# A change to a kernel

A Trainium2 kernel in Tile. Each change is traced through the code before it is run; then its result is given, and at the end why.

## The inputs

From the reference program:

~~~python
D_MODEL = 1024
BATCH = 1
SEQ = 512
DEPTH = 2
WINDOWS = (128, 512, 2048)
DILATIONS = (1, 4, 16)
N_GROUPS = 3
HEADS_PER_GROUP = 8
HEAD_DIM = 128
N_ATTN_HEADS = N_GROUPS * HEADS_PER_GROUP
ATTN_OUT_WIDTH = HEADS_PER_GROUP * HEAD_DIM
QKV_WIDTH = N_GROUPS * 3 * HEADS_PER_GROUP * HEAD_DIM
NUM_BUCKETS = 32
MAX_DISTANCE = 2048
LRU_WIDTH = D_MODEL
LRU_BLOCKS = 4
LRU_BLOCK_WIDTH = LRU_WIDTH // LRU_BLOCKS
LRU_CONV_WIDTH = 4
LRU_C = 8.0
D_FF = 3 * D_MODEL
FFN_CONV_WIDTH = 3
RMS_EPS = 1e-6
NEG_INF = -1e30
N_ATTN_LAYERS = (DEPTH + 1) // 2
N_LRU_LAYERS = DEPTH // 2
kernel_name = "hybrid_dilated_attn_rglru_convffn"
_drawn_inputs = setup_inputs
def setup_inputs(seed: int = 0) -> dict:
    key = jax.random.key(seed)
    ks = jax.random.split(key, 32)
    f32 = jnp.float32
    nrm = lambda k, shape, s: jax.random.normal(k, shape, f32) * s
    gain = lambda k: 1.0 + 0.05 * jax.random.normal(k, (DEPTH, D_MODEL), f32)
    a_target = jax.random.uniform(ks[20], (N_LRU_LAYERS, LRU_WIDTH), f32, 0.9, 0.999)
    p = a_target ** (1.0 / LRU_C)
    lam = jnp.log(p) - jnp.log1p(-p)
    return {
        "x": nrm(ks[0], (BATCH, SEQ, D_MODEL), 1.0),
        "norm_mix_pre": gain(ks[1]),
        "norm_mix_post": gain(ks[2]),
        "norm_ffn_pre": gain(ks[3]),
        "norm_ffn_post": gain(ks[4]),
        "rel_bias": nrm(ks[5], (NUM_BUCKETS, N_ATTN_HEADS), 0.5),
        "attn_w_qkv": nrm(ks[6], (N_ATTN_LAYERS, D_MODEL, QKV_WIDTH), D_MODEL ** -0.5),
        "attn_w_o": nrm(ks[7], (N_ATTN_LAYERS, ATTN_OUT_WIDTH, D_MODEL), ATTN_OUT_WIDTH ** -0.5),
        "lru_w_in": nrm(ks[8], (N_LRU_LAYERS, D_MODEL, 2 * LRU_WIDTH), D_MODEL ** -0.5),
        "lru_conv_w": nrm(ks[9], (N_LRU_LAYERS, LRU_CONV_WIDTH, LRU_WIDTH), LRU_CONV_WIDTH ** -0.5),
        "lru_conv_b": nrm(ks[10], (N_LRU_LAYERS, LRU_WIDTH), 0.02),
        "lru_ga_w": nrm(ks[11], (N_LRU_LAYERS, LRU_BLOCKS, LRU_BLOCK_WIDTH, LRU_BLOCK_WIDTH), LRU_BLOCK_WIDTH ** -0.5),
        "lru_ga_b": nrm(ks[12], (N_LRU_LAYERS, LRU_BLOCKS, LRU_BLOCK_WIDTH), 0.02),
        "lru_gx_w": nrm(ks[13], (N_LRU_LAYERS, LRU_BLOCKS, LRU_BLOCK_WIDTH, LRU_BLOCK_WIDTH), LRU_BLOCK_WIDTH ** -0.5),
        "lru_gx_b": nrm(ks[14], (N_LRU_LAYERS, LRU_BLOCKS, LRU_BLOCK_WIDTH), 0.02),
        "lru_lambda": lam,
        "lru_w_out": nrm(ks[15], (N_LRU_LAYERS, LRU_WIDTH, D_MODEL), LRU_WIDTH ** -0.5),
        "ffn_w_up": nrm(ks[16], (DEPTH, D_MODEL, 2 * D_FF), D_MODEL ** -0.5),
        "ffn_conv_w": nrm(ks[17], (DEPTH, FFN_CONV_WIDTH, 2 * D_FF), FFN_CONV_WIDTH ** -0.5),
        "ffn_conv_b": nrm(ks[18], (DEPTH, 2 * D_FF), 0.02),
        "ffn_w_down": nrm(ks[19], (DEPTH, D_FF, D_MODEL), D_FF ** -0.5),
    }
def setup_inputs(seed=0):
    import zlib
    import numpy as np
    out = dict(_drawn_inputs(seed))
    spreads = {}
    factors = {'lru_ga_b': 28.589, 'lru_gx_b': 8.0}
    for name, (base, spread) in spreads.items():
        noise = np.random.default_rng([zlib.crc32(name.encode()), seed]).standard_normal(out[name].shape)
        drawn = base * np.exp(spread * noise) if base else spread * noise
        out[name] = __import__('jax').numpy.asarray(drawn.astype(out[name].dtype))
    for name, factor in factors.items():
        out[name] = (out[name] * factor).astype(out[name].dtype)
    return out
~~~

## The kernel

This version passes the check below. Parts that the changes do not touch are left out, as marked.

~~~python
import math
from contextlib import ExitStack
import numpy as np
import concourse.bass as bass
import concourse.tile as tile
from concourse import mybir
from concourse.masks import make_identity
from concourse._compat import with_exitstack
F32 = mybir.dt.float32
F32R = mybir.dt.float32r
I32 = mybir.dt.int32
AF = mybir.ActivationFunctionType
ALU = mybir.AluOpType
AX = mybir.AxisListType
P = 128
S = 512
D = 1024
KD = D // P
HEADS = 8
HD = 128
D_FF = 3 * D
EPS = 1e-6
NEG = -1e30
BUCKETS = 32
MAX_DISTANCE = 2048
SCALE = HD**-0.5
TOE = 384
W_UNITS = 8
RAW_BUFS = 3
GEN_BUFS = 29
TOE_BUFS = 2
CP_PAD = 8
WARM = 14
SHORT_ORDER = [
    ([0, 1], [0, 1, 2]), ([0], [3]), ([2, 3], [0]), ([1], [3]), ([2, 3], [1]), ([2], [2, 3]), ([3], [2, 3]),
]
LAST_ORDER = [
    ([0, 1], [0, 1, 2]), ([2], [0]), ([0], [3]), ([1], [3]), ([3], [0]), ([2, 3], [1]), ([2], [2, 3]), ([3], [2, 3]),
]
VALUE_STEPS = [("l", 1, 1), ("l", 2, 0), ("l", 2, 1), ("l", 3, 0), ("l", 3, 1), ("s", 0, 0)]
VALUE_STEPS += [("s", 0, 2), ("s", 0, 3), ("s", 1, 0), ("s", 1, 1), ("s", 1, 2), ("s", 1, 3)]
def _bucket(dist):
    max_exact = BUCKETS // 2
    d = np.maximum(dist, 1).astype(np.float64)
    large = max_exact + (
        np.log(d / max_exact) / np.log(MAX_DISTANCE / max_exact) * (BUCKETS - max_exact)
    ).astype(np.int32)
    large = np.minimum(large, BUCKETS - 1)
    return np.where(dist < max_exact, dist, large).astype(np.int32)
def _layout_constants():
    onehot = np.zeros((BUCKETS + 1, 3, TOE), np.float32)
    j = np.arange(TOE)
    n0, n1 = 255 - j, 127 - j
    rows = [
        np.where((n0 >= 0) & (n0 <= 128), _bucket(np.clip(n0, 0, 128)), BUCKETS),
        np.where((n1 >= 0) & (n1 <= 127), _bucket(np.clip(n1, 0, 127) * 4), BUCKETS),
        np.where((n1 >= 0) & (n1 <= 127) & (n1 % 4 == 0), _bucket(np.clip(n1, 0, 127) // 4 * 16), BUCKETS),
    ]
    for g in range(3):
        onehot[rows[g], g, j] = 1.0
    p = np.arange(P)
    e = np.zeros((P, 4, P), np.float32)
    for a in range(4):
        e[p, a, 32 * a + p // 4] = 1.0
    back = (p[:, None] % 32 == p[None, :] // 4).astype(np.float32)
    block = (p[:, None] // 32 == np.arange(4)[None, :]).astype(np.float32)
    res = (p[:, None] % 4 == np.arange(4)[None, :]).astype(np.float32)
    return {"c_onehot": onehot, "c_e": e, "c_back": back, "c_res": np.concatenate([res, block], 1)}
@with_exitstack
# ... lines 70 to 98 left out
):
    nc = tc.nc
    ctx.enter_context(tc.manual_schedule())
    cp = ctx.enter_context(tc.tile_pool(name="cp", bufs=1))
    twice = cp.tile([P, CP_PAD], F32, tag="pad", name="pad")
    htp = ctx.enter_context(tc.tile_pool(name="htp", bufs=1))
    wp = ctx.enter_context(tc.tile_pool(name="wp", bufs=W_UNITS))
    gp = ctx.enter_context(tc.tile_pool(name="gp", bufs=GEN_BUFS))
    sp = ctx.enter_context(tc.tile_pool(name="sp", bufs=8))
    pp = ctx.enter_context(tc.tile_pool(name="pp", bufs=8, space=bass.MemoryType.PSUM))
    dp = ctx.enter_context(tc.tile_pool(name="dp", bufs=1, space=bass.MemoryType.DRAM))
    uid = [0]
    def nm(s):
        uid[0] += 1
        return f"{s}{uid[0]}"
    def gen(dt=F32, s="g"):
        return gp.tile([P, 512], dt, tag="g", name=nm(s))
    def psum(s="ps"):
        return pp.tile([P, 512], F32, tag="ps", name=nm(s))
    def small(cols, s="s"):
        return sp.tile([P, cols], F32, tag=f"s{cols}", name=nm(s))
    mm = nc.tensor.matmul
    ident = cp.tile([P, P], F32, tag="ident", name="ident")
    make_identity(nc, ident)
    xs_sb = []
    def load_x(t, cuts=1):
        xt = htp.tile([P, D], F32, tag="x", name=nm("x"), bufs=4)
        n = D // cuts
        for i in range(cuts):
            c = slice(i * n, (i + 1) * n)
            nc.sync.dma_start(xt[:, c], x[0, t * P : (t + 1) * P, c])
        return xt
    def gains(*srcs, eng=nc.gpsimd):
        g = cp.tile([P, 2, D], F32, tag="gain", name=nm("gain"))
        for i, (src, layer) in enumerate(srcs):
            row = src[layer]
            eng.dma_start(g[:, i, :], bass.AP(tensor=row.tensor, offset=row.offset, ap=[[0, P], [1, D]]))
        return [g[:, i, :] for i in range(2)]
    def split(hi, lo, raw):
        nc.scalar.activation(hi, raw, AF.Copy)
        nc.vector.tensor_tensor(lo, raw, hi.bitcast(F32), op=ALU.subtract)
    plan = []
    state = {"dma": 0, "cv": 0, "live": 0, "next": 0, "read": 0, "hold": False}
    raws, units, pieces = {}, {}, []
    sides, first_tiles = [], []
    total = {}
    def parts_of(kind, raw):
        if kind == "feat":
            return [raw[:, :, m * P : (m + 1) * P] for m in range(2)]
        if kind == "held":
            total["held"] = raw
            return []
        if kind in ("value", "sum0", "sum"):
            return [raw[:, 2 * i : 2 * i + 2, :] for i in range(2)]
        if kind == "rows":
            return [raw[:, i : i + 1, :] for i in range(2)]
        return [raw]
    def pump(limit=2, now=False):
        for _ in range(limit):
            while not pieces and state["cv"] < state["dma"]:
                i = state["cv"]
                pieces.extend((i, j, u) for j, u in enumerate(parts_of(plan[i][0], raws.pop(i))))
                state["cv"] += 1
            if pieces and state["live"] < W_UNITS:
                i, j, raw = pieces.pop(0)
                last = not pieces
                if plan[i][0] in ("sum0", "sum"):
                    raw = added(plan[i][0], j, raw)
                    if last:
                        state["read"] += 1 + (plan[i][0] == "sum0")
                        last = False
                hi, lo = (
                    wp.tile([P] + list(raw.shape[1:]), F32R, tag=t, name=nm("w" + t)) for t in ("hi", "lo")
                )
                if i < 2 or now:
                    low_parts()
                    h = raw.shape[1] // 2
                    cuts = [(slice(None), slice(0, h)), (slice(None), slice(h, 2 * h))]
                    if raw.shape[1] == 1:
                        cuts = [(slice(None), slice(0, 1), slice(n, n + 512)) for n in (0, 512)]
                    for c in cuts:
                        split(hi[c], lo[c], raw[c])
                    state["read"] += last
                else:
                    nc.scalar.activation(hi, raw, AF.Copy)
                    low_parts()
                    late.append((i, j, lo, raw, hi, last))
                units[i, j] = (hi, lo)
                state["live"] += 1
            loads()
    late = []
    def low_parts():
        for _, _, lo, raw, hi, last in late:
            nc.vector.tensor_tensor(lo, raw, hi.bitcast(F32), op=ALU.subtract)
            state["read"] += last
        late.clear()
    def added(kind, j, raw):
        if kind == "sum0" and j == 0:
            total["sum"] = cp.tile([P, 4, 512], F32, tag="gain", name=nm("sum"))
        h = slice(2 * j, 2 * j + 2)
        part = total["sum"][:, h, :]
        nc.vector.tensor_tensor(part, total["held"][:, h, :] if kind == "sum0" else part, raw, op=ALU.add)
        return part
    def loads():
        while state["dma"] < len(plan) and state["dma"] - state["read"] < RAW_BUFS:
            load()
    def load():
        i = state["dma"]
        kind, kd, cols, srcs = plan[i]
        raw = wp.tile([P, kd, cols], F32, tag="raw", name=nm("raw"), bufs=RAW_BUFS)
        at = 0
        for src, n in srcs:
            if i < 2:
                for k in (0, 2):
                    nc.sync.dma_start(raw[:, k : k + 2, :], src[:, k : k + 2, :])
            else:
                nc.sync.dma_start(raw[:, :, at : at + n] if kd == 4 and cols == 512 else raw[:, at : at + n, :], src)
            at += n
        raws[i] = raw
        state["dma"] += 1
    def chunk():
        i = state["next"]
        state["next"] += 1
        return i
    def take(i, j):
        while (i, j) not in units:
            before = state["live"]
            pump(1, True)
            assert before != state["live"]
        if any((i, j) == key[:2] for key in late):
            low_parts()
        return units[i, j]
    def done(n=1):
        state["live"] -= n
    def side(steps, delay=1, late=False):
        sides.append([delay, steps, late])
    def tick():
        run_sides(False)
        if not state["hold"]:
            pump(1 if state["live"] >= W_UNITS - 2 else 2)
        else:
            low_parts()
            loads()
        run_sides(True)
    def run_sides(late):
        for s in list(sides):
            if s[2] != late:
                continue
            s[0] -= 1
            if s[0] <= 0:
                try:
                    s[0] = next(s[1])
                except StopIteration:
                    sides.remove(s)
    def drain():
        while sides:
            tick()
    def w_cols(w, c0):
        plan.append(("feat", KD, 256, [(w[:, c0 : c0 + 256].rearrange("(k p) c -> p k c", p=P), KD)]))
    def w_value(w, *cuts):
        for i in range(2):
            rows = w[i * 512 : (i + 1) * 512, :]
            plan.append(
                ("value", 4, 512, [(rows[:, c0 : c0 + n].rearrange("(k p) c -> p k c", p=P), n) for c0, n in cuts])
            )
    def w_quarter(kind, w, i, cuts):
        rows = w[i * 512 : (i + 1) * 512, :]
        plan.append(
            (kind, 4, 512, [(rows[:, c0 : c0 + n].rearrange("(k p) c -> p k c", p=P), n) for c0, n in cuts])
        )
    def w_rows(w, r0):
        plan.append(("rows", 2, D, [(w[r0 : r0 + 256, :].rearrange("(k p) c -> p k c", p=P), 2)]))
    PASSES = [(0, 0), (0, 1), (1, 0)]
    def mm3(dst, l, r, start, stop):
        for n, (a, b) in enumerate(PASSES):
            mm(dst, l[a], r[b], start=start and n == 0, stop=stop and n == 2)
    def rms(parts, before=None, after=None):
        ss, b, v, y, q = small(2), small(1), small(1), small(1), small(1)
        for i, h in enumerate(parts):
            junk = gen(s="junk")
            nc.scalar.activation(junk, h, AF.Square, accum_out=ss[:, i : i + 1])
            if i == 0:
                if before:
                    before()
                nc.vector.tensor_scalar(b, ss[:, 0:1], 1.0 / D, EPS, op0=ALU.mult, op1=ALU.add)
        if after:
            after()
        nc.scalar.activation(y, ss[:, 1:2], AF.Sqrt, scale=1.0 / D, bias=b)
        nc.vector.scalar_tensor_tensor(v, ss[:, 1:2], 1.0 / D, b, op0=ALU.mult, op1=ALU.add)
# ... lines 288 to 291 left out
    def root_table():
        one = small(1)
        nc.scalar.activation(one, ident[:, 0:1], AF.Sqrt)
    def halves(ap):
        return [ap[:, 0:512], ap[:, 512:1024]]
    def new_hT():
        return tuple(htp.tile([P, KD, S], F32R, tag=f"hT{i}", name=nm(f"hT{i}")) for i in range(2))
    def prenorm(t, hT, g, wait):
        xh, gh = halves(xs_sb[t]), halves(g)
        xs = [gen(s="xs") for _ in range(2)]
        def gained(i):
            nc.vector.tensor_tensor(xs[i], xh[i], gh[i], op=ALU.mult)
        y, q = rms(xh, lambda: gained(0), lambda: gained(1))
        for i in range(2):
            nc.vector.tensor_scalar(xs[i], xs[i], y, q, op0=ALU.mult, op1=ALU.mult)
        yield wait
        transposed(t, xs, hT)
    def transposed(t, xs, hT, parts=(0, 1)):
        for i in parts:
            ps = psum("tr")
            for k in range(4):
                nc.tensor.transpose(ps[:, k * P : (k + 1) * P], xs[i][:, k * P : (k + 1) * P], ident)
            ps3 = ps.rearrange("p (k c) -> p k c", k=4)
            hi = hT[0][:, 4 * i : 4 * i + 4, t * P : (t + 1) * P]
            lo = hT[1][:, 4 * i : 4 * i + 4, t * P : (t + 1) * P]
            nc.scalar.activation(hi, ps3, AF.Copy)
            nc.vector.tensor_tensor(lo, ps3, hi.bitcast(F32), op=ALU.subtract)
    def first_norm(tiles, g):
# ... lines 320 to 333 left out
        nc.vector.tensor_scalar(b, ss, -0.5 / D, -0.5 * EPS, op0=ALU.mult, op1=ALU.add)
        yield xs
        nc.vector.scalar_tensor_tensor(v, s1, -0.5 / D, b, op0=ALU.mult, op1=ALU.add)
        nc.scalar.activation(y, v, AF.Sqrt, scale=-2.0)
# ... lines 338 to 344 left out
        for j, t in enumerate(tiles):
            for i, h in enumerate(halves(xs_sb[t])):
                nc.vector.scalar_tensor_tensor(
                    xs[t][i], h, y[:, j : j + 1], halves(g)[i], op0=ALU.mult, op1=ALU.mult
                )
        yield xs
    def postnorm(t, banks, g, final):
        xh, gh = halves(xs_sb[t]), halves(g)
        u = [gen(s="post") for _ in range(2)]
        def gained(i):
            nc.vector.tensor_tensor(u[i], banks[i], gh[i], op=ALU.mult)
        y, q = rms(banks, lambda: gained(0), lambda: gained(1))
        nc.vector.tensor_tensor(y, y, q, op=ALU.mult)
        for i in range(2):
            nc.vector.scalar_tensor_tensor(xh[i], u[i], y, xh[i], op0=ALU.mult, op1=ALU.add)
            if final:
                nc.sync.dma_start(out[0, t * P : (t + 1) * P, i * 512 : (i + 1) * 512], xh[i])
    def norms(t, banks, post_g, pre_g, hT):
        state["hold"] = t >= 2
        postnorm(t, banks, post_g, hT is None)
        if hT is not None:
            yield from prenorm(t, hT, pre_g, 3 if t == 3 else 4)
        if t == 3:
            state["hold"] = False
    def feat(W, hT, dst, n0, n1):
        for k in range(KD):
            mm3(
                dst[:, n0:n1],
                [w[:, k, :] for w in W],
                [h[:, k, n0:n1] for h in hT],
                k == 0,
                k == KD - 1,
            )
    def feat_tiles(n, hT, sink, halves=False):
        if halves:
            ids = [chunk() for _ in range(n)]
            W = {}
            banks = [psum() for _ in range(2 * n)]
            for hf in range(2):
                for j in range(2 * n):
                    if not hf:
                        W[j] = take(ids[j // 2], j % 2)
                    feat(W[j], hT, banks[j], hf * 256, hf * 256 + 256)
                    if hf:
                        done()
                        sink(j, banks[j])
                    tick()
            return
        for c in range(n):
            i = chunk()
            for m in range(2):
                ps = psum()
                feat(take(i, m), hT, ps, 0, S)
                done()
                sink(2 * c + m, ps)
                tick()
    def rows_proj(nchunks, act, order, post, pre):
        A = {}
        seq = []
        for _, cs in order:
            seq += [k for c in cs for k in (2 * c, 2 * c + 1) if k not in seq]
        def prep(n):
            for k in seq[:n]:
                a = None if k in A else act(k)
                if a:
                    A[k] = a
        def run():
            return rows_run(nchunks, A, prep, seq, order, post, pre)
        return prep, run
    def rows_run(nchunks, A, prep, seq, order, post, pre):
        post_g, pre_g = gains(*[g for g in (post, pre) if g is not None])
        hT = new_hT() if pre is not None else None
        W, banks = {}, {}
        left = {}
        uses = {k: 8 for k in range(2 * nchunks)}
        root_table()
        for tiles, chunks in order:
            for c in chunks:
                if c not in W:
                    i = chunk()
                    W[c] = (i, 0), (i, 1)
                last = len(tiles) == 1
                if last:
                    prep(seq.index(2 * c) + 4)
                    loop = [[(tiles[0], i, kk) for i in range(2) for kk in range(2)]]
                else:
                    loop = [[(t, i, kk) for t in tiles for i in range(2)] for kk in range(2)]
                for n, part in enumerate(loop):
                    prep(seq.index(2 * c + n) + 3)
                    for t, i, kk in part:
                        k = 2 * c + kk
                        if t not in banks:
                            banks[t] = [psum("acc"), psum("acc")]
                            left[t] = [2 * nchunks, 2 * nchunks]
                        mm3(
                            banks[t][i],
                            [a[:, t * P : (t + 1) * P] for a in A[k]],
                            [v[:, 0, i * 512 : (i + 1) * 512] for v in take(*W[c][kk])],
                            left[t][i] == 2 * nchunks,
                            left[t][i] == 1,
                        )
                        left[t][i] -= 1
                        uses[k] -= 1
                        if not uses[k]:
                            done()
                    for t in tiles:
                        if left[t] == [0, 0]:
                            side(norms(t, banks[t], post_g, pre_g, hT))
                    tick()
        return hT
    def act_split(srcs):
        def f(k):
            if isinstance(srcs, dict) and k not in srcs:
                return None
            hi, lo = gen(F32R, "ahi"), gen(F32R, "alo")
            split(hi, lo, srcs[k])
            return hi, lo
        return f
    def columns(parts):
        n = sum(c for _, c in parts)
        st = gen(s="st")
        at = 0
        for src, c in parts:
            nc.gpsimd.dma_start(st[at : at + c, :P], src)
            at += c
        ps = psum("cols")
        nc.tensor.transpose(ps[:, :n], st[:n, :P], ident[:n, :n])
        res = cp.tile([P, n], F32, tag=f"cols{n}", name=nm("cols"), bufs=4 if n == 96 else 1)
        nc.vector.tensor_copy(res, ps[:, :n])
        return res
    ffn_cols, lru_cols = {}, []
    def feature_columns():
        v = lambda r: r.rearrange("(j p) -> j p", p=P)
        v2 = lambda r: r.rearrange("n (j p) -> (n j) p", p=P)
        cl = columns(
            [(v(lru_conv_w[0, k]), 8) for k in range(4)]
            + [(v(lru_conv_b[0]), 8), (v2(lru_ga_b[0]), 8), (v2(lru_gx_b[0]), 8), (v(lru_lambda[0]), 8)]
        )
        lam = cl[:, 56:64]
        la, z, sv, s2, qv = (small(8) for _ in range(5))
        c8 = cp.tile([P, 8], F32, tag="c8", name="c8")
        nc.vector.scalar_tensor_tensor(z, lam, -1.0, lam, op0=ALU.mult, op1=ALU.min)
        nc.scalar.activation(z, z, AF.Exp)
        nc.vector.tensor_scalar(sv, z, 2.0, None, op0=ALU.add)
        nc.vector.reciprocal(sv, sv)
        nc.vector.tensor_tensor(sv, sv, z, op=ALU.mult)
        nc.vector.tensor_tensor(s2, sv, sv, op=ALU.mult)
        nc.vector.tensor_scalar(qv, s2, 1.0 / 17.0, None, op0=ALU.mult)
        for n in (15, 13, 11, 9, 7, 5, 3):
            nc.vector.scalar_tensor_tensor(qv, qv, 1.0 / n, s2, op0=ALU.add, op1=ALU.mult)
        nc.vector.scalar_tensor_tensor(qv, qv, 1.0, sv, op0=ALU.add, op1=ALU.mult)
        nc.vector.tensor_scalar(la, lam, 0.0, 8.0, op0=ALU.min, op1=ALU.mult)
        nc.vector.scalar_tensor_tensor(c8, qv, -16.0, la, op0=ALU.mult, op1=ALU.add)
        nc.vector.tensor_scalar(cl[:, 56:64], c8, -1.0, None, op0=ALU.mult)
        nc.vector.tensor_scalar(twice, c8, 2.0, None, op0=ALU.mult)
        lru_cols.extend([cl, c8])
        yield 1
        for layer in range(2):
            cw, cb = ffn_conv_w[layer], ffn_conv_b[layer]
            ca = columns([(v(cw[0]), 48), (v(cw[1]), 48)])
            cc = columns([(v(cw[2]), 48), (v(cb), 48)])
            ffn_cols[layer] = (ca, cc)
            yield 1
    def ffn(layer, hT, post, pre):
        ca, cc = ffn_cols[layer]
        def conv(ps, j):
            u = gen(s="u")
            nc.scalar.activation(
                u, ps, AF.Identity, scale=cc[:, j : j + 1], bias=cc[:, 48 + j : 49 + j]
            )
            for d, wc in ((1, ca[:, 48 + j : 49 + j]), (2, ca[:, j : j + 1])):
                nc.vector.scalar_tensor_tensor(
                    u[:, d:], ps[:, : S - d], wc, u[:, d:], op0=ALU.mult, op1=ALU.add
                )
            return u
        gv = []
        def sink(b, ps, j):
            m = b % 2
            if b < 2:
                u = conv(ps, 2 * j + m)
                nc.scalar.activation(u, u, AF.Gelu_apprx_tanh)
                gv.append(u)
            else:
                u = conv(ps, 24 + 2 * j + m)
                nc.vector.tensor_tensor(gv[2 * j + m], gv[2 * j + m], u, op=ALU.mult)
# ... lines 530 to 532 left out
        for j in range(12):
            if j == 11:
                prep(3)
            feat_tiles(2, hT, lambda b, ps: sink(b, ps, j), j == 0)
        return run()
    def attention(hT, post, pre):
        e_sb = gen(s="e")
        back = cp.tile([P, P], F32, tag="back", name="back")
        res2 = cp.tile([P, 8], F32, tag="res", name="res")
        res, block = res2[:, 0:4], res2[:, 4:8]
        rowv = [dp.tile([8, TOE], F32, name=f"rowv{g}") for g in range(3)]
        skew = [dp.tile([8, P, TOE], F32, name=f"skew{g}") for g in range(3)]
        def biases():
            rb = cp.tile([BUCKETS + 1, 24], F32, tag="rb", name="rb")
            nc.gpsimd.memset(rb, NEG)
            nc.gpsimd.dma_start(rb[:BUCKETS, :], rel_bias)
            ohs = [gen(s="oh") for _ in range(3)]
            for g in range(3):
                nc.gpsimd.dma_start(ohs[g][: BUCKETS + 1, :TOE], c_onehot[:, g, :])
            yield 1
            for g in range(3):
                bv = gen(s="bv")
                ps = psum("bv")
                mm(ps[:8, :TOE], rb[:, g * 8 : (g + 1) * 8], ohs[g][: BUCKETS + 1, :TOE], start=True, stop=True)
                nc.vector.tensor_copy(bv[:8, :TOE], ps[:8, :TOE])
                nc.gpsimd.dma_start(rowv[g], bv[:8, :TOE])
                nc.gpsimd.dma_start(
                    skew[g],
                    bass.AP(tensor=rowv[g].tensor, offset=rowv[g].offset, ap=[[TOE, 8], [0, P], [1, TOE]]),
                )
                yield 3
            nc.gpsimd.dma_start(e_sb, c_e.rearrange("p a u -> p (a u)"))
            nc.gpsimd.dma_start(back, c_back)
            nc.gpsimd.dma_start(res2, c_res)
            yield 1
            yield from feature_columns()
        def toeplitz(dst, g, h, n):
            o = skew[g].offset + h * P * TOE + 127
            nc.gpsimd.dma_start(dst, bass.AP(tensor=skew[g].tensor, offset=o, ap=[[TOE - 1, P], [1, n]]))
        vrows = []
        st0 = cp.tile([P, 4, 2, 8], F32, tag="st0", name="st0")
        o0 = []
        def qk(ps, scale, permute):
            o = gen(s="qk")
            dst = o.rearrange("p (r u) -> p r u", r=4) if permute else o
            src = ps.rearrange("p (u r) -> p r u", r=4) if permute else ps
            if scale is not None:
                nc.scalar.activation(dst, src, AF.Copy, scale=scale)
            else:
                nc.vector.tensor_copy(dst, src)
            return o
        def values(vs):
            ids = [chunk(), chunk()]
            banks = {}
            begin = first_tiles[0] if first_tiles else None
            for t in range(4):
                if begin and t < 2:
                    begin(t)
                banks[t] = psum("v")
                for u in range(4):
                    W = take(ids[u // 2], u % 2)
                    steps = [(k, a, b) for k in (2 * u, 2 * u + 1) for a, b in PASSES]
                    if begin and t == 0:
                        steps.sort(key=lambda s: PASSES.index(s[1:]))
                    for k, a, b in steps:
                        mm(
                            banks[t],
                            hT[a][:, k, t * P : (t + 1) * P],
                            W[b][:, k % 2, :],
                            start=(k, a, b) == (0, 0, 0),
                            stop=(k, a, b) == (KD - 1, 1, 0),
                        )
                    if t == 3 and u % 2:
                        done(2)
                if begin and t == 0:
                    continue
                if begin and t == 1:
                    begin(2)
                for u in (0, 1) if begin and t == 1 else (t,):
                    o = gen(s="v")
                    nc.scalar.activation(o, banks[u], AF.Copy)
                    vs.append(o)
                tick()
        def sums(n):
            def cut(i, j, h):
                return hT[h][:, 4 * i : 4 * i + 4, j * 256 : (j + 1) * 256]
            made, run = {}, []
            terms_of = {
                3: [((1, 1), 1), ((0, 1), -1)],
                2: [((0, 0), 1)],
                4: [((1, 0), -1)],
                1: [((0, 1), 1), ((0, 0), -1)],
            }
            def make(*names):
                for name in names:
                    if name in (3, 1):
                        run[:] = [gp.tile([P, 4, 256], F32, tag="run", name=nm("run"), bufs=1)]
                    hi, lo = (htp.tile([P, 4, 256], F32R, tag="x", name=nm("T"), bufs=4) for _ in range(2))
                    made[name] = hi, lo
                    r = run[0]
                    parts = [(cut(*ij, x).bitcast(F32), sg) for ij, sg in terms_of[name] for x in range(2)]
                    if name in (3, 1):
                        (a, _), (b, _) = parts[:2]
                        nc.vector.tensor_tensor(r, a, b, op=ALU.add)
                        parts = parts[2:]
                    for a, sg in parts:
                        nc.vector.tensor_tensor(r, r, a, op=ALU.add if sg > 0 else ALU.subtract)
                    nc.scalar.activation(hi, r, AF.Copy)
                    yield 1
                    nc.vector.tensor_tensor(lo, r, hi.bitcast(F32), op=ALU.subtract)
                    yield 1
            return made, make
        def product(banks, act):
            i = chunk()
            for j in range(2):
                W = take(i, j)
                for u in range(2):
                    for k in range(2):
                        for n, (a, b) in enumerate(PASSES):
                            mm(
                                banks[u],
                                act(a)[:, 2 * j + k, u * P : (u + 1) * P],
                                W[b][:, k, :],
                                start=(j, k, n) == (0, 0, 0),
                                stop=(j, k, n) == (1, 1, 2),
                            )
                done()
        def value_steps(p0):
            vds = [dp.tile([S, 512], F32, name=f"vrows{p0 + i}") for i in range(2)]
            vrows.extend(vds)
            T, make = sums(p0)
            def block(i, j):
                return lambda a: hT[a][:, 4 * i : 4 * i + 4, j * 256 : (j + 1) * 256]
            def total_of(name):
                return lambda a: T[name][a]
            def two():
                return [psum("vq") for _ in range(2)]
            def out(p, s, tiles):
                for u in range(2):
                    t = 2 * s + u
                    nc.sync.dma_start(vds[p][t * P : (t + 1) * P, :], tiles[u])
            def each(dst, a, b, op):
                for u in range(2):
                    nc.vector.tensor_tensor(dst[u], a[u], b[u], op=op)
            def steps():
                q = two()
                c = [gen(s="c") for _ in range(2)]
                product(q, block(0, 0))
                for u in range(2):
                    nc.scalar.activation(c[u], q[u], AF.Copy)
                q = two()
                product(q, block(1, 0))
                o = [gen(s="v") for _ in range(2)]
                each(o, c, q, ALU.add)
                out(0, 0, o)
                side(make(3, 2), late=True)
                yield
                chunk()
                q = two()
                y = [gen(s="y") for _ in range(2)]
                product(q, total_of(3))
                each(y, c, q, ALU.add)
                side(make(4), late=True)
                yield
                q = two()
                product(q, total_of(2))
                each(y, q, y, ALU.subtract)
                each(c, q, c, ALU.subtract)
                side(make(1), late=True)
                yield
                q = two()
                product(q, block(1, 1))
                each(c, q, c, ALU.subtract)
                yield
                q = two()
                product(q, total_of(4))
                o = [gen(s="v") for _ in range(2)]
                each(o, y, q, ALU.subtract)
                out(1, 0, o)
                yield
                chunk()
                q = two()
                product(q, total_of(1))
                each(y, y, q, ALU.add)
                each(c, c, q, ALU.subtract)
                out(1, 1, y)
                out(0, 1, c)
                yield
            return steps()
        def by_residue(vd, vs):
            for r in range(4):
                o = gen(s="vp")
                nc.sync.dma_start(o, vd.rearrange("(u r) c -> r u c", r=4)[r])
                vs.append(o)
        def qk_sink(q, k, permute):
            def f(b, ps):
                (q if b % 4 < 2 else k).append(qk(ps, SCALE if b % 4 < 2 else None, permute))
            return f
        def vtile(vs, t, part):
            return vs[t][:, part * P : (part + 1) * P]
        def scores(dst, ps, bias, mx):
            nc.vector.tensor_tensor_reduce(
                dst, ps, bias, scale=1.0, scalar=3 * NEG, op0=ALU.add, op1=ALU.max, accum_out=mx
            )
        def local(h, hh, q, k, v):
            T = gp.tile([P, 256], F32, tag="toe", name=nm("toe"), bufs=TOE_BUFS)
            toeplitz(T, 0, h, 256)
            L = [gen(s="L") for _ in range(2)]
            Sp = [psum("S") for _ in range(2)]
            mx = small(4)
            for a in range(4):
                o = (a % 2) * 256
                lo, k0 = (P, 0) if a == 0 else (0, (a - 1) * P)
                mm(Sp[a // 2][:, o + lo : o + 256], q[hh][:, a * P : (a + 1) * P], k[hh][:, k0 : (a + 1) * P],
                   start=True, stop=True)
            for a in range(4):
                o = (a % 2) * 256
                lo = P if a == 0 else 0
                scores(L[a // 2][:, o + lo : o + 256], Sp[a // 2][:, o + lo : o + 256], T[:, lo:], mx[:, a : a + 1])
            neg = small(4)
            nc.vector.tensor_scalar(neg, mx, -1.0, None, op0=ALU.mult)
            nc.vector.tensor_copy(st0[:, :, 0, h], mx)
            for a in range(4):
# ... lines 756 to 758 left out
                nc.scalar.activation(ls, ls, AF.Exp, bias=neg[:, a : a + 1], accum_out=st0[:, a, 1, h : h + 1])
            yield 3
            blocks = [(a, j) for a in range(4) for j in range(2) if a or j]
            pts = {}
            for c in range(2):
# ... lines 764 to 773 left out
                for n, b in enumerate(grp):
                    pts[b] = pt[:, n * P : (n + 1) * P]
            yield 1
            po = psum("O")
            for a in range(4):
# ... lines 779 to 783 left out
            od = dp.tile([P, 512], F32, name=f"o0d{h}")
            nc.sync.dma_start(od, o)
            o0.append(od)
        def strided(h, hh, qks, v, ahead=None):
# ... lines 788 to 792 left out
            def exps(L, neg, gi):
                for r in range(4):
                    c = slice(r * P, (r + 1) * P)
                    nc.scalar.activation(
                        L[:, c], L[:, c], AF.Exp, bias=neg[:, r : r + 1],
                        accum_out=s12[:, 4 * gi + r : 4 * gi + r + 1],
                    )
            for gi in range(2):
                q, k = qks[gi]
                T = gp.tile([P, 256], F32, tag="toe", name=nm("toe"), bufs=TOE_BUFS)
                toeplitz(T[:, :P], gi + 1, h, P)
                ps = psum("S")
                for r in range(4):
                    c = slice(r * P, (r + 1) * P)
                    mm(ps[:, c], q[hh][:, c], k[hh][:, c], start=True, stop=True)
                L = gen(s="L")
                for r in range(4):
# ... lines 810 to 812 left out
                if ahead and not gi:
                    n1 = small(4)
                    nc.vector.tensor_scalar(n1, mx[:, 0:4], -1.0, None, op0=ALU.mult)
                    exps(L, n1, 0)
                    yield 1
            M, nM, den, rden, w = small(4), small(4), small(4), small(4), small(8)
            c0, c1 = w[:, 0:4], w[:, 4:8]
            nc.vector.tensor_tensor(M, mx[:, 0:4], mx[:, 4:8], op=ALU.max)
            nc.vector.tensor_tensor(M, M, st1[:, 0, h, :], op=ALU.max)
            nc.vector.tensor_scalar(nM, M, -1.0, None, op0=ALU.mult)
            nc.vector.tensor_tensor(c0, st1[:, 0, h, :], M, op=ALU.subtract)
            if ahead:
# ... lines 825 to 829 left out
            exps(Ls[1], nM, 1)
            yield 1
            nc.vector.tensor_tensor(den, c0, st1[:, 1, h, :], op=ALU.mult)
            if ahead:
# ... lines 834 to 848 left out
            )
            yield 2 if ahead else 3
            pts = []
            for L in Ls:
# ... lines 853 to 859 left out
            pc = psum("c0")
            mm(pc[:, :16], back, cb, start=True, stop=True)
            cm, cn = small(16), small(4)
            nc.vector.tensor_tensor(
# ... lines 864 to 868 left out
            nc.vector.tensor_tensor(o3, o3, cn.unsqueeze(2).to_broadcast([P, 4, P]), op=ALU.mult)
            yield 2 if ahead else 4
            po = psum("O")
            for r in range(4):
                c = slice(r * P, (r + 1) * P)
                for gi in range(2):
                    mm(po[:, c], vtile(v, r, 2 * gi + hh), pts[gi][:, c], start=gi == 0, stop=gi == 1)
            pt0 = psum("OT")
            for a in range(4):
                c = slice(a * P, (a + 1) * P)
                nc.tensor.transpose(pt0[:, c], ow[:, c], ident)
            o = gen(s="oT")
            nc.scalar.activation(o.rearrange("p (u r) -> p r u", r=4), po.rearrange("p (r u) -> p r u", r=4), AF.Copy)
            nc.vector.tensor_tensor(o, o, pt0, op=ALU.add)
            oT[h] = o
        st1_box, oT = [], {}
        def regroup():
            sel = gen(s="sel")
            nc.vector.tensor_tensor(
                sel[:, :256].rearrange("p (m r) -> p m r", r=4),
                st0.rearrange("p a s h -> p (a s h)").unsqueeze(2).to_broadcast([P, 64, 4]),
                res.unsqueeze(1).to_broadcast([P, 64, 4]),
                op=ALU.mult,
            )
            yield 1
            pst = psum("st")
            for a in range(4):
                mm(pst[:, :64], e_sb[:, a * P : (a + 1) * P], sel[:, a * 64 : (a + 1) * 64], start=a == 0, stop=a == 3)
            st1 = cp.tile([P, 2, 8, 4], F32, tag="st1", name="st1")
            nc.vector.tensor_copy(st1.rearrange("p s h r -> p (s h r)"), pst[:, :64])
            st1_box.append(st1)
        build = biases()
        next(build)
        def one(g):
            yield next(g)
        def value_all():
            for p0 in (0, 2):
                yield from value_steps(p0)
        steps = value_all()
        def step(*at):
            if at in VALUE_STEPS:
                next(steps)
                tick()
        for hp in range(4):
            q, k = [], []
            if hp % 2 == 0:
                v = []
                values(v)
            if hp == 0:
                first_tiles.clear()
                side(build)
            sink = qk_sink(q, k, False)
            for j in range(2):
                feat_tiles(1, hT, lambda m, ps: sink(2 * j + m, ps))
                step("l", hp, j)
            for hh in range(2):
                side(local(2 * hp + hh, hh, q, k, v), 1 + hh)
        side(regroup(), 4)
        prep, run = rows_proj(4, act_split(oT), LAST_ORDER, post, pre)
        for hp in range(4):
            qs, ks, v = [], [], []
            last = hp == 3
            sink = qk_sink(qs, ks, True)
            heads = []
            for j in range(4):
                if j == 3:
                    by_residue(vrows[hp], v)
                if j == 1 and last:
                    prep(2)
                if j == 2 and last:
                    both = [(qs[:2], ks[:2])]
                    heads = [strided(6 + hh, hh, both, v, True) for hh in range(2)]
                    for hh, g in enumerate(heads):
                        side(one(g), 1 + hh)
                feat_tiles(1, hT, lambda m, ps: sink(2 * j + m, ps))
                step("s", hp, j)
            if last:
                both.append((qs[2:], ks[2:]))
                for hh, g in enumerate(heads):
                    next(g)
                    side(g, 1 + hh)
                prep(4)
                for t in range(4):
                    xs_sb[t] = load_x(t)
            else:
                both = [(qs[2 * g : 2 * g + 2], ks[2 * g : 2 * g + 2]) for g in range(2)]
                for hh in range(2):
                    side(strided(2 * hp + hh, hh, both, v), 1 + hh)
        return run()
    def lru(hT, post, pre):
        cl, c8 = lru_cols
        xb, xs = [], []
        def conv(ps, j):
            u = gen(s="xb")
            nc.scalar.activation(u, ps, AF.Identity, scale=cl[:, 24 + j : 25 + j], bias=cl[:, 32 + j : 33 + j])
            for d in (1, 2, 3):
                wc = cl[:, (3 - d) * 8 + j : (3 - d) * 8 + j + 1]
                nc.vector.scalar_tensor_tensor(
                    u[:, d:], ps[:, : S - d], wc, u[:, d:], op0=ALU.mult, op1=ALU.add
                )
            hi, lo = gen(F32R, "xhi"), gen(F32R, "xlo")
            split(hi, lo, u)
            xb.append(u)
            xs.append((hi, lo))
        hs, rs, gb = [], {}, []
        def gates(n):
            W = take(chunk(), 0)
# ... lines 976 to 993 left out
        def decay(ns):
# ... lines 995 to 1003 left out
            for j in js:
                a, th, sq = at[j]
                nc.vector.scalar_tensor_tensor(th, sq, 1.0, th, op0=ALU.add, op1=ALU.mult)
                nc.vector.tensor_scalar(th, th, 0.0, None, op0=ALU.max)
            pump(1)
            for j in js:
# ... lines 1010 to 1016 left out
        def gate(j):
            if j < len(hs) and j < len(gb):
                nc.vector.tensor_tensor(hs[j], hs[j], gb[j], op=ALU.mult)
        def gate_out(j2):
            def f(m, ps):
                u = gen(s="gb")
                nc.scalar.activation(u, ps, AF.Gelu_apprx_tanh)
                gb.append(u)
                gate(len(gb) - 1)
            feat_tiles(1, hT, f)
        feat_tiles(2, hT, lambda j, ps: conv(ps, j), True)
        feat_tiles(1, hT, lambda m, ps: conv(ps, 4 + m))
        gates(0)
        feat_tiles(1, hT, lambda m, ps: conv(ps, 6 + m))
        for n in (1, 2, 3):
            gates(n)
# ... lines 1033 to 1041 left out
    qkv, w_in = attn_w_qkv[0], lru_w_in[0]
    def quarters(p0):
        def q(kind, i, f):
            return kind, qkv, i, [(g * 3 * D + 2 * D + (p0 + f) * 256, 256) for g in (1, 2)]
        return [
            [q("value", 0, 0), q("value", 1, 0)],
            [q("held", 0, 0), q("sum0", 0, 1)],
            [q("sum", 1, 1)],
            [q("sum", 1, 0)],
            [q("value", 1, 1)],
            [q("held", 0, 1), q("sum0", 1, 1)],
        ]
    parts = iter(quarters(0) + quarters(2))
    def value_part(*at):
        if at in VALUE_STEPS:
            for q in next(parts):
                w_quarter(*q)
    for hp in range(4):
        if hp % 2 == 0:
            w_value(qkv, (2 * D + hp * 256, 512))
        for j in range(2):
            w_cols(qkv, j * D + hp * 256)
            value_part("l", hp, j)
    for hp in range(4):
        for c, (g, j) in enumerate(((1, 0), (1, 1), (2, 0), (2, 1))):
            w_cols(qkv, g * 3 * D + j * D + hp * 256)
            value_part("s", hp, c)
    for c in range(4):
        w_rows(attn_w_o[0], c * 256)
# ... lines 1071 to 1085 left out
    def warm_up():
        one, ps = gen(F32R, "one"), psum("warm")
        nc.vector.memset(one.bitcast(F32), 1.0)
        for _ in range(WARM):
            mm(ps, one[:, :P], one, start=True, stop=True)
    hT = new_hT()
    warm_up()
# ... lines 1093 to 1101 left out
    def start(t):
        if t == 0:
            next(norm_of[0])
            xs = next(norm_of[0])
            pump(1)
            transposed(0, xs[0], hT, (0,))
            pump(1)
            transposed(0, xs[0], hT, (1,))
            pump(1)
            next(norm_of[1])
            pump(1)
        elif t == 1:
            transposed(1, next(norm_of[1])[1], hT)
            next(norm_of[2])
        else:
            xs = next(norm_of[2])
            transposed(2, xs[2], hT)
            transposed(3, xs[3], hT)
# ... lines 1120 to 1122 left out
    hT = lru(hT, (norm_mix_post, 1), (norm_ffn_pre, 1))
    ffn(1, hT, (norm_ffn_post, 1), None)
    drain()
_INS = [
# ... lines 1127 to 1130 left out
def kernel(**inputs):
    import numpy as _np
    import concourse.bacc as _bacc
    import concourse.tile as _tile
    from concourse import mybir as _mybir
    from concourse.bass_utils import run_bass_kernel_spmd as _run
    nc = _bacc.Bacc("TRN2", target_bir_lowering=False, num_devices=1, dynamic_dma_scratch_size=8192)
    arrays, args = {}, []
    consts = _layout_constants()
    for name, value in [(n, inputs[n]) for n in _INS] + list(consts.items()):
        a = _np.ascontiguousarray(value)
        arrays[f"in_{name}_dram"] = a
        args.append(nc.dram_tensor(f"in_{name}_dram", a.shape, _mybir.dt.from_np(a.dtype), kind="ExternalInput").ap())
    args.append(nc.dram_tensor("out_0_dram", (1, S, D), _mybir.dt.float32, kind="ExternalOutput").ap())
# ... lines 1145 to 1149 left out
~~~

## The check

Each version is built for the chip and then run in the instruction-level simulator with its race detector on. The run must end, and the outputs must be finite and agree with the reference within bounds. A version can fail by a data race, a semaphore race, a deadlock, NaN or inf, wrong values, a read of memory that it has not written, or a refusal by the build. The simulator fills memory that was never written with NaN and refuses most reads of bytes that still belong to an earlier tile. Tile gives a tile its slot at its first write; tiles of one tag take their slots in the order in which the code first writes them, while other ready work may be reordered; a deadlock over slots is found when the kernel is built. The race detector takes semaphore waits and drains, with what follows from them, as order. Queue order serves between TensorE's matmuls and transposes, except in the row-tile case below; on another engine it does not order a compute instruction's write after an earlier compute instruction's read, whatever the distance. It also counts as data races, when nothing orders them, two engines on one PSUM bank and 32-partition quadrant, reads included; two matmuls from different row tiles of one tiling mode into one bank and quadrant; and two Pool instructions in which different Q7 cores both read or both write the same 16 partitions, the cores being counted from each operand's start partition. A wait on an engine's compute instruction covers its earlier compute instructions. Most reads of SBUF or PSUM bytes last written under another tensor's name are refused, padding included.

## Change 1, to the kernel above

~~~diff
--- before.py
+++ after.py
@@ -236,7 +236,6 @@
         run_sides(False)
         if not state["hold"]:
             pump(1 if state["live"] >= W_UNITS - 2 else 2)
-        else:
             low_parts()
             loads()
         run_sides(True)
@@ -657,7 +656,7 @@
                                 stop=(j, k, n) == (1, 1, 2),
                             )
                 done()
-        def value_steps(p0):
+        def value_steps(p0, after=None):
             vds = [dp.tile([S, 512], F32, name=f"vrows{p0 + i}") for i in range(2)]
             vrows.extend(vds)
             T, make = sums(p0)
@@ -685,7 +684,6 @@
                 o = [gen(s="v") for _ in range(2)]
                 each(o, c, q, ALU.add)
                 out(0, 0, o)
-                side(make(3, 2), late=True)
                 yield
                 chunk()
                 q = two()
@@ -717,8 +715,10 @@
                 each(c, c, q, ALU.subtract)
                 out(1, 1, y)
                 out(0, 1, c)
+                if after:
+                    after()
                 yield
-            return steps()
+            return (lambda: side(make(3, 2), late=True)), steps()
         def by_residue(vd, vs):
             for r in range(4):
                 o = gen(s="vp")
@@ -902,12 +902,16 @@
         def one(g):
             yield next(g)
         def value_all():
-            for p0 in (0, 2):
-                yield from value_steps(p0)
+            ready, second = value_steps(2)
+            begin, first = value_steps(0, ready)
+            begin()
+            yield
+            yield from first
+            yield from second
         steps = value_all()
         def step(*at):
             if at in VALUE_STEPS:
-                next(steps)
+                next(steps, None)
                 tick()
         for hp in range(4):
             q, k = [], []
@@ -917,6 +921,8 @@
             if hp == 0:
                 first_tiles.clear()
                 side(build)
+            if hp == 1:
+                next(steps)
             sink = qk_sink(q, k, False)
             for j in range(2):
                 feat_tiles(1, hT, lambda m, ps: sink(2 * j + m, ps))
~~~

### Trace

1. The diff, hunk by hunk.
   - `tick`: the `else:` goes, so `low_parts()` and `loads()` run after `pump` when not held, and nothing runs when held. It touches tags `raw` (3 slots), `hi`/`lo` (8 slots) and the list `late`.
   - `value_steps(p0, after=None)`: a new parameter. The lines that create `vds` and extend `vrows` are unchanged.
   - First step of `steps()`: `side(make(3, 2), late=True)` is removed.
   - Last step: `after()` is called after `out(0, 1, c)`. The function now returns a starter lambda and the generator. It touches tag `x` (4 slots) and tag `run` (1 slot).
   - `value_all`: `value_steps(2)` is called, then `value_steps(0, ready)`, then `begin()`, an extra `yield`, then `first` and `second`. `step` uses `next(steps, None)`.
   - Head-pair loop: at `hp == 1` one `next(steps)` is made.

2. `tick`. Could a held tick leave a low part unwritten before its matmul? `take` closes this with `if any((i, j) == key[:2] for key in late): low_parts()`. Outside hold, each tick now flushes what its own `pump` appended, after the `hi` write that the subtraction reads.

3. Could `take` fail `assert before != state["live"]` during a hold, since `loads()` no longer runs there? Before the hold, the last normal tick ended with `low_parts(); loads()`, so `dma - read` is 3 or the plan is spent. Within the hold, `pump(1, True)` splits at once, adds to `read` on a chunk's last piece and calls `loads()`. A loaded raw is therefore available when the next chunk is needed. A `held` chunk yields no pieces, but the `while not pieces` loop passes on to `sum0`, and the two occupy two of three raw slots. The accounting holds.

4. Step alignment. `next(steps)` at `hp == 1` builds both pairs, calls `begin()` and stops at the bare `yield`. The 12 entries of `VALUE_STEPS` then drive 6 yields of `first` and 6 of `second`:
   - `("l",1,1)`, `("l",2,0)`, `("l",2,1)`, `("l",3,0)`, `("l",3,1)`, `("s",0,0)` run `first` (p0 = 0);
   - `("s",0,2)`, `("s",0,3)`, `("s",1,0)` to `("s",1,3)` run `second` (p0 = 2).

   The plan inserts `quarters(0) + quarters(2)` at the same keys, so each `product` meets its own weights and chunk numbers agree. The twelfth call reaches `second`'s final yield, so no step is lost.

5. Sums. Do tags `x` and `run` stand the earlier start? `make(3, 2)` for p0 = 0 takes four `x` slots of 4 KiB at `hp == 1`. The first `xs_sb` tiles were consumed by the first normalisation (partly left out), and `xs_sb` is reloaded only in the last strided pair. `make(4)` is started after `product(q, total_of(3))`, and `make(1)` after `product(q, total_of(2))`, so their predecessors' last readers are already written. `after()` follows `product(q, total_of(1))`, so `T[4]` and `T[1]` have had their last readers when the second `make(3, 2)` wants slots. `run` is renewed at names 3 and 1, and `make(1)` of the first round has ended by then, since `product(q, total_of(1))` could use it. Nothing cyclic appears.

6. Is `T[3]` of the second round made before `total_of(3)` looks it up? The starter runs at `("s",0,0)`, and the use is at `("s",0,3)`. The ticks of several `feat_tiles(1, ...)` calls lie between, and `make(3, 2)` needs four short delays. The name is present. For the first round, the start at `hp == 1` precedes the use at `("l",2,0)` by more ticks than before.

7. Names and indices: `vrows`. `value_steps` runs these at call time, not on the first `next`:
   `vds = [dp.tile([S, 512], F32, name=f"vrows{p0 + i}") for i in range(2)]`
   `vrows.extend(vds)`
   The new order is `ready, second = value_steps(2)` and only then `begin, first = value_steps(0, ready)`. The list is therefore `[vrows2, vrows3, vrows0, vrows1]`. In the old loop, p0 = 0 was called first, which gave 0, 1, 2, 3. Does any reader index by position? Yes: `by_residue(vrows[hp], v)` in the strided loop. At `hp == 0` it reads the tile named `vrows2`, and at `hp == 1` `vrows3`.

8. What has been written in `vrows2` at that read? `by_residue` at `hp == 0` is called at `j == 3`, before `feat_tiles` and before `step("s", 0, 3)`. Only `("s",0,2)`, the first step of `second`, has run. Its only store is `out(0, 0, o)`, with p = 0 and s = 0, so t = 0, 1: rows 0 to 255 of `vrows2`. Rows 256 to 511 come from `out(0, 1, c)` in the sixth step, at `("s",1,3)`, which is written far later.

9. What does the read cover? `vd.rearrange("(u r) c -> r u c", r=4)[r]` for r = 0 to 3 takes rows r, r+4, ..., r+508: 128 rows each, of which u = 64 to 127 lie at rows 256 and above. Half of each of the four loads reads DRAM that nothing has written. Could Tile order the load after the later store? The load comes first in program order, so the later store is the one that waits for it. The store cannot supply it.

10. `hp == 1`: `by_residue(vrows[1], v)` at `j == 3` reads `vrows3` after `("s",1,2)` and before `("s",1,3)`. `out(1, 0, o)` came in step 5 of `second`, at `("s",1,2)`, so rows 0 to 255 exist, but `out(1, 1, y)` is in step 6. The upper half is unwritten again. For `hp` 2 and 3 the tiles read are `vrows0` and `vrows1`: fully written, but values of the wrong heads, which alone would be finite and wrong.

11. Remaining places. The partial store and the loads share a tile that Tile tracks, so no unordered pair follows from the swap. No new operand shape, engine or space arises: the same tags and sizes are used, and `next(steps, None)` only softens exhaustion.

12. Weighing. The swapped `vrows` order is certain on every schedule. Its first effect is the residue load of head pair 0 reading rows 256 to 511 of `vrows2` before any store to them. Wrong heads for pairs 2 and 3 come later. The never-written bytes are NaN in the simulator, so a report of NaN is the nearest alternative, but the fault met first is the read itself. The forecast is a failure by a read of unwritten memory.

Verdict before the run: it reads memory that it has not written, or goes out of bounds (chance of passing: 3 in 100).

### Result

The version produced NaN or inf.

~~~text
NonfiniteError: vrows2_579 has 32768 nan elements, 50%
~~~

## Why change 1 failed

Another version passed the same check. Against the failing version:

~~~diff
--- before.py
+++ after.py
@@ -138,7 +138,7 @@
         nc.scalar.activation(hi, raw, AF.Copy)
         nc.vector.tensor_tensor(lo, raw, hi.bitcast(F32), op=ALU.subtract)
     plan = []
-    state = {"dma": 0, "cv": 0, "live": 0, "next": 0, "read": 0, "hold": False}
+    state = {"dma": 0, "cv": 0, "live": 0, "next": 0, "read": 0, "rows": False, "hold": False}
     raws, units, pieces = {}, {}, []
     sides, first_tiles = [], []
     total = {}
@@ -236,6 +236,7 @@
         run_sides(False)
         if not state["hold"]:
             pump(1 if state["live"] >= W_UNITS - 2 else 2)
+        if state["rows"]:
             low_parts()
             loads()
         run_sides(True)
@@ -417,6 +418,7 @@
         left = {}
         uses = {k: 8 for k in range(2 * nchunks)}
         root_table()
+        state["rows"] = True
         for tiles, chunks in order:
             for c in chunks:
                 if c not in W:
@@ -450,6 +452,7 @@
                         if left[t] == [0, 0]:
                             side(norms(t, banks[t], post_g, pre_g, hT))
                     tick()
+        state["rows"] = False
         return hT
     def act_split(srcs):
         def f(k):
@@ -568,7 +571,7 @@
         def toeplitz(dst, g, h, n):
             o = skew[g].offset + h * P * TOE + 127
             nc.gpsimd.dma_start(dst, bass.AP(tensor=skew[g].tensor, offset=o, ap=[[TOE - 1, P], [1, n]]))
-        vrows = []
+        vrows = {}
         st0 = cp.tile([P, 4, 2, 8], F32, tag="st0", name="st0")
         o0 = []
         def qk(ps, scale, permute):
@@ -658,7 +661,7 @@
                 done()
         def value_steps(p0, after=None):
             vds = [dp.tile([S, 512], F32, name=f"vrows{p0 + i}") for i in range(2)]
-            vrows.extend(vds)
+            vrows.update({p0: vds[0], p0 + 1: vds[1]})
             T, make = sums(p0)
             def block(i, j):
                 return lambda a: hT[a][:, 4 * i : 4 * i + 4, j * 256 : (j + 1) * 256]
~~~

`value_all` calls `ready, second = value_steps(2)` before `begin, first = value_steps(0, ready)`, and `vrows.extend(vds)` runs at the call. The list becomes vrows2, vrows3, vrows0, vrows1, while `by_residue(vrows[hp], v)` indexes by head pair.

At `hp == 0`, `j == 3`, it reads vrows2. Only `("s", 0, 2)` has run for `second`, so only `out(0, 0, o)` has stored: rows 0 to 255. Each residue load takes 128 rows of 512, 65536 elements; its u = 64 to 127 lie at row 256 or above: 64 × 512 = 32768, half. That matches the message, which names the tile; it does not say which load, likely r = 0.

The passing kernel called `value_steps(0)` first, from its loop, so append order equalled head order. The repair's `vrows = {}` and `vrows.update({p0: vds[0], p0 + 1: vds[1]})` key by head pair: a cure. vrows0 is complete after `("s", 0, 0)`.

The deciding rule is in the code: position is taken as head pair, and the unwritten rows of vrows2 here read NaN, since the check fills never-written memory with NaN. A chip would be harmed too: by the code it would load unwritten rows, and all four head pairs would get another pair's values (not run).

The trace in hindsight. No printed line contradicts steps 1 to 11. Step 12 and the verdict found the right load but named the wrong kind of failure: they put a refused read of unwritten memory first and NaN second, and the run reported the NaN that the load met in vrows2. Step 7 decided it: the append order "`[vrows2, vrows3, vrows0, vrows1]`" against `vrows[hp]`. Steps 8 and 9 recount: rows 0 to 255 stored, half of each load unwritten, as the message's 50% shows. Step 4's counts hold too: 12 entries, six yields per round. The wrong heads of steps 10 and 12 are not run; the passing version lacks them, since its keys follow `p0`. Step 5 rested in part on the left-out lines of `first_norm`. The passing run supports the early `begin()` and the two rounds of sums, which it keeps; it does not settle steps 2 and 3 for this version's `tick`, which the repair also changes with a `rows` flag.

To carry over. When a change reorders calls to a function that appends to a shared list at call time, recompute the list's order and check every reader that indexes it by position, including which stores have been issued before each read.
